# A change to a kernel

A Trainium2 kernel in raw Bass. Each change is traced through the code before it is run; then its result is given, and at the end why.

## The inputs

From the reference program:

~~~python
D_MODEL = 1024
BATCH = 1
SEQ = 256
DEPTH = 1
GLA_HEADS = 4
GLA_DK = D_MODEL // 16
GLA_DV = D_MODEL // 8
GLA_LOWRANK = 16
GLA_TAU = 16.0
GLA_CHUNK = 64
MOBA_HEADS = 4
MOBA_DH = 128
MOBA_BLOCK = 256
MOBA_TOPK = 3
MOBA_QCHUNK = 32
NUM_BUCKETS = 32
MAX_DISTANCE = 128
MAX_EXACT = NUM_BUCKETS // 2
D_FF = 2816
FFN_RES = 0.5
EPS = 1e-6
N_MOD = 9
GLA_QK_W = GLA_HEADS * GLA_DK
GLA_V_W = GLA_HEADS * GLA_DV
MOBA_W = MOBA_HEADS * MOBA_DH
IN_SIZES = (GLA_QK_W, GLA_QK_W, GLA_V_W, GLA_LOWRANK, GLA_V_W, MOBA_W, MOBA_W, MOBA_W, D_MODEL, D_MODEL)
IN_WIDTH = sum(IN_SIZES)
DEPTH_2 = 2
HEAD_DIM = 64
CONV_CH = 256
CONV_WIDTH = 3
HGRN_HEADS = 4
HGRN_DK = 64
HGRN_DV = 64
HGRN_QK = HGRN_HEADS * HGRN_DK
HGRN_WIDTH = HGRN_HEADS * HGRN_DV
CHUNK = 64
FOX_HEADS = 8
FOX_WIDTH = FOX_HEADS * HEAD_DIM
Q_BLOCK = 128
MIX_WIDTH = CONV_CH + HGRN_WIDTH + FOX_WIDTH
MIX_IN = sum(MIX_IN_SIZES)
MASK_VALUE = -1e30
_drawn_inputs = setup_inputs
def setup_inputs(seed=0):
    out = dict(first_inputs(seed))
    for name, value in second_inputs(seed + 1).items():
        if name != "x":
            out[name + "_2"] = value
    return out
def setup_inputs(seed=0):
    import zlib
    import numpy as np
    out = dict(_drawn_inputs(seed))
    spreads = {}
    factors = {'b_ada': 4.005,
     'norm_ff1': 4.383,
     'norm_mix': 2.799,
     'b_gla_lr': 5.848,
     'gla_norm': 6.442,
     'norm_ff2': 4.536,
     'ffn1_norm_2': 3.597,
     'hgrn_out_gain_2': 8.0,
     'fox_q_gain_2': 8.0,
     'fox_k_gain_2': 8.0,
     'ffn2_norm_2': 5.39}
    for name, (base, spread) in spreads.items():
        noise = np.random.default_rng([zlib.crc32(name.encode()), seed]).standard_normal(out[name].shape)
        drawn = base * np.exp(spread * noise) if base else spread * noise
        out[name] = __import__('jax').numpy.asarray(drawn.astype(out[name].dtype))
    for name, factor in factors.items():
        out[name] = (out[name] * factor).astype(out[name].dtype)
    return out
~~~

## The kernel

This version passes the check below. Parts that the changes do not touch are left out, as marked.

~~~python
from contextlib import ExitStack
import concourse.bass as bass
from concourse import mybir
import numpy as np
F32 = mybir.dt.float32
F32R = mybir.dt.float32r
U8 = mybir.dt.uint8
ALU = mybir.AluOpType
ACT = mybir.ActivationFunctionType
AX_X = mybir.AxisListType.X
P = 128
T = 256
TT = T // P
D = 1024
KD = D // P
F = 2816
KF = F // P
RING = 4
# ... lines 19 to 26 left out
EPS = 1e-6
# ... lines 28 to 42 stand in the diff
ATT_HEADS = [4, 8, 8]
ATT_DH = [128, 64, 64]
ATT_FIRST = [10, 7, 7]
LIN_DV = [128, 64, 64]
Q_AT, K_AT = 4, 6
LIN_AT = [0, 2, 2]
def chunk_columns():
# ... lines 50 to 61 left out
    for layer in (1, 2):
        ffn(2 * layer)
        add(f"in{layer}", [SLOT] * len(MIX_CHUNKS))
# ... lines 65 to 72 stand in the diff
    n = 0
    names = sorted(FIRST, key=FIRST.get)
    for name in names:
        UNIT[name] = n
# ... lines 77 to 81 left out
FOLLOWS = {"down1": "up2", "down2": "in1", "out1": "up3", "down3": "up4", "down4": "in2", "out2": "up5"}
SPLITS = ["up0", "in0", "branch", "out0", "up1", "up2", "in1", "out1", "up3", "up4", "in2", "out2", "up5"]
# ... lines 84 to 109 left out
def build(nc, a, out):
    with ExitStack() as ctx:
        ctx.enter_context(nc.allow_non_contiguous_dma(reason="two vectors of a few elements"))
        def sb(name, shape, dt=F32):
            return ctx.enter_context(nc.sbuf_tensor(name, shape, dt))
        def sem(name):
            return ctx.enter_context(nc.semaphore(name))
        raw = sb("raw", [P, RING, SLOT])
        early = ExitStack()
        ada_early = early.enter_context(nc.sbuf_tensor("ada_early", [P, KD, 2 * D], F32))
        early.close()
# ... lines 121 to 129 stand in the diff
        work = sb("work", [P, 4, T])
        silu, hid = work[:, 0:2], work[:, 2:4]
        gate_up = work[:].rearrange("p (a b) t -> p a b t", a=2)
        dec = work[:].rearrange("p (a b) t -> p a b t", a=2)
        f8 = work[0:8]
# ... lines 135 to 141 stand in the diff
        qz = in_turn[:].rearrange("p (a t) -> p a t", t=T)
        const = sb("const", [P, C_N])
        ones = sb("ones", [P, P])
        vec_a = sb("vec_a", [P, P])
# ... lines 146 to 150 left out
        eps = sb("eps", [P, 1])
# ... lines 152 to 166 left out
        st_max = sb("st_max", [P, 2, 8])
# ... lines 168 to 173 left out
        hidden = ExitStack()
        hhi = hidden.enter_context(nc.sbuf_tensor("hhi", [P, KF, T], F32R))
# ... lines 176 to 181 stand in the diff
        gat = sb("gat", [P, 20, T])
        lq, lk = gat[:, 16:18], gat[:, 18:20]
        mask_in = gat[:].rearrange("p a t -> p (a t)")[:, 0:(len(LEVELS) - 1) * P]
# ... lines 185 to 187 left out
        xqk = sb("xqk", [P, 2, 2, T])
        cross = sb("cross", [P, 4, P])
        prob = sb("prob", [P, 384])
        prob_t = sb("prob_t", [P, 384])
        psum = [ctx.enter_context(nc.psum_tensor(f"bank{i}", [P, 512], F32)) for i in range(4)]
        wide = ctx.enter_context(nc.psum_tensor("wide", [P, 1024], F32))
        ps_score = ctx.enter_context(nc.psum_tensor("ps_score", [P, 512], F32))
        ps_turn = ctx.enter_context(nc.psum_tensor("ps_turn", [P, 512], F32))
        acc = psum[0:2]
# ... lines 197 to 206 left out
        chunk_used = sem("chunk_used")
        evacuated = sem("evacuated")
# ... lines 209 to 235 left out
        uhi_ready = sem("uhi_ready")
        ulo_ready = sem("ulo_ready")
        mixed = sem("mixed")
        pe_glr, dve_glr, pe_z = sem("pe_glr"), sem("dve_glr"), sem("pe_z")
# ... lines 240 to 245 stand in the diff
        diffs, decays = sem("diffs"), sem("decays")
        xqk_ready, level_ready, level_taken = sem("xqk_ready"), sem("level_ready"), sem("level_taken")
        lin_ready, lin_taken = sem("lin_ready"), sem("lin_taken")
        lin_sq, lin_stat, lin_rms = sem("lin_sq"), sem("lin_stat"), sem("lin_rms")
        gate_sig = sem("gate_sig")
        f_ready, f_taken, f_log, negc_ready = sem("f_ready"), sem("f_taken"), sem("f_log"), sem("negc_ready")
        scores_ready, max_ready, exp_ready = sem("scores_ready"), sem("max_ready"), sem("exp_ready")
        prob_ready, prob_turned, prob_t_ready = sem("prob_ready"), sem("prob_turned"), sem("prob_t_ready")
        att_ready, att_taken = sem("att_ready"), sem("att_taken")
# ... lines 255 to 260 left out
        A_GLAN, A_BGL, A_HG, A_FQ, A_FK = 112, 113, 115, 117, 119
# ... lines 262 to 272 left out
        for at, name in ((A_HG, "hgrn_out_gain_2"), (A_FQ, "fox_q_gain_2"), (A_FK, "fox_k_gain_2")):
# ... lines 274 to 304 left out
        def next_gain(name):
            if name == "down1":
                return gain_f[:]
            return norm_gain(FOLLOWS[name])[0] if name in FOLLOWS else None
        def tiles_of(tile, m, it=0, per=0):
            if isinstance(it, int):
                return tile[:, m]
            return tile[:, bass.ds(it * per + m, 1)].rearrange("p a t -> p (a t)")
        def column(tile, m, it=0, per=0):
# ... lines 314 to 318 left out
        def kview(tile, slot, k, width):
            return tile[:, slot, 0:k * width].rearrange("p (k c) -> p k c", k=k)
        def score_bank(m, t):
            return ps_mod if m and t % 2 else ps_score
# ... lines 323 to 415 left out
        def _(pool):
# ... lines 417 to 474 left out
            def level_scale(m, l):
# ... lines 476 to 478 left out
                pool.wait_ge(decays, m * (len(LEVELS) - 1) + l + 1)
                if l >= 2:
                    pool.wait_ge(level_ready, m * len(LEVELS) + l - 1)
                nc.gpsimd.tensor_tensor(xl, halves(lk, s)[0], dl, ALU.mult)
# ... lines 483 to 489 stand in the diff
                    return vec_b[:, at:at + 1]
# ... lines 491 to 496 left out
                nc.gpsimd.tensor_tensor(y, y, b_, ALU.mult).then_inc(conv_ready, 1)
# ... lines 498 to 511 stand in the diff
                        level_diffs(m, l)
                if m:
                    conv(m)
            def affine(name, dst):
                g, b = norm_gain(name)
                i = STATS.index(name)
                for kk in range(4):
                    pool.wait_ge(scaled, 4 * i + kk + 1)
# ... lines 520 to 551 left out
        def _(act):
# ... lines 553 to 558 left out
            def split_ahead(n, it=0):
                if n + HI_LEAD < len(COLS):
                    split_hi(n + HI_LEAD, it)
            def split_u(name, ready, at):
                for kk in range(4):
                    act.wait_ge(ready, at + kk + 1)
                    nc.scalar.copy(uhi[:, 2 * kk:2 * kk + 2], u[:, 2 * kk:2 * kk + 2]).then_inc(uhi_ready, 2)
            def root_of_mean(name):
                i = STATS.index(name)
                act.wait_ge(stat, i + 1 + (i > 2))
                w = T if i < 3 else T + TT
                nc.scalar.activation(rstd[:, 0:w], ps_stat[:, 0:w], ACT.Sqrt, bias=eps[:], scale=1.0 / D).then_inc(rms, 1)
# ... lines 571 to 579 stand in the diff
                nc.scalar.activation(rstd_f, ps_stat[:, 0:T], ACT.Sqrt, bias=eps[:], scale=1.0 / D).then_inc(rms_f, 1)
                act.wait_ge(mean_f, 1)
                nc.scalar.activation(rstd[:, 0:T], sumsq_f, ACT.Sqrt, bias=eps[:], scale=1.0 / D).then_inc(rms_f, 1)
            def ffn(i):
                n0, e0 = seg(f"up{i}")
                def step(t, it=0):
                    dst = tiles_of(hhi, t, it, RING)
                    if i < 2:
                        act.wait_ge(chunk_used, it * RING + RING + n0 + t + 1)
                        nc.scalar.activation(silu[:, t % 2], acc[(e0 + t) % 2][:, 0:T], ACT.Silu).then_inc(silu_ready, 1)
# ... lines 590 to 592 left out
                    else:
# ... lines 594 to 598 left out
                        nc.scalar.copy(dst, pair[:, 1]).then_inc(hhi_ready, 1)
                up_turns(act, i, step)
                n0, e0 = seg(f"down{i}")
                g = next_gain(f"down{i}")
                def down(t, it=0):
                    split_ahead(n0 + t, it)
                    if t % 2 and g is not None:
                        gained_hi(g, e0 + t // 2, t // 2, it, 2, 2)
                with act.Fori(0, 2 * KD // RING - 1) as it:
                    for t in range(RING):
# ... lines 609 to 621 stand in the diff
                            act.wait_ge(evacuated, 2 + e0 + 1)
                        link(nc.scalar.activation(t_, z, ACT.Abs))
                        link(nc.scalar.activation(t_, t_, ACT.Exp, scale=-1.0))
                        if m:
                            link(nc.scalar.activation(gat[:, 12:14], z, ACT.Exp, scale=-1.0))
                        nc.scalar.activation(l_, t_, ACT.Ln, bias=1.0).then_inc(l_ready, 1)
                        if m:
                            for hp in range(2):
                                j = 2 * (m - 1) + hp
                                ins = nc.scalar.activation(gat[:, 14 + hp], gat[:, 12 + hp], ACT.Ln, bias=1.0,
                                                           scale=lb[:, j:j + 1])
                            ins.then_inc(l_ready, 1)
                            act.wait_ge(f_taken, m)
# ... lines 635 to 641 stand in the diff
                        c = 2 * (m - 1) + (s == K_AT + 1)
                        for half_, ps in enumerate((ps_turn, ps_score)):
                            act.wait_ge(qk_summed, 2 * c + half_ + 1)
                            link(nc.scalar.activation(qk_sq[:, 2 * half_:2 * half_ + 2],
# ... lines 646 to 698 stand in the diff
                          a["x"][0].rearrange("(a p) d -> p a d", p=P)).then_inc(x_in, 16)
# ... lines 700 to 702 left out
            nc.scalar.activation(c_act[:], vec_a[:, A_C:A_C + 8], ACT.Silu).then_inc(c_ready, 1)
            act.wait_ge(lb_in, 1)
            nc.scalar.activation(lbt[:, 4:8], lbt[:, 0:4], ACT.Exp).then_inc(lb_exp, 1)
# ... lines 706 to 731 left out
        def _(dve):
            link = Chain(dve, dve_done)
            def split_lo(n, it=0):
                cols = COLS[n]
                dve.wait_ge(hi_ready, it * RING + n + 1)
                nc.vector.tensor_tensor(wlo[:, n % RING, 0:cols], raw[:, n % RING, 0:cols],
                                        whi[:, n % RING, 0:cols].bitcast(F32), ALU.subtract).then_inc(lo_ready, 1)
            def split_ahead(n, it=0):
                if n + LO_LEAD < len(COLS):
                    split_lo(n + LO_LEAD, it)
            def split_u(name):
                q = SPLITS.index(name)
                for kk in range(4):
                    s = slice(2 * kk, 2 * kk + 2)
# ... lines 746 to 756 stand in the diff
                link(nc.vector.reciprocal(rstd[:, 0:T], rstd[:, 0:T]))
                for kk in range(4):
                    s = slice(2 * kk, 2 * kk + 2)
# ... lines 760 to 765 left out
            def scale_of(name):
                dve.wait_ge(rms, STATS.index(name) + 1)
# ... lines 768 to 899 left out
            def level_take(m, l):
                dve.wait_ge(level_ready, m * len(LEVELS) + l + 1)
                if m == 0 and l == 1:
                    dve.wait_ge(intra_clear, 1)
                if l == 0:
                    ins = nc.vector.tensor_copy(cross[:], wide[:].rearrange("p (a b c) -> p a b c", b=2, c=P)[:, :, 0])
                else:
                    ins = nc.vector.copy_predicated(intra[:], level_mask[:, l - 1].unsqueeze(1).to_broadcast([P, 8, P]),
                                                    wide[:].rearrange("p (a c) -> p a c", c=P))
                ins.then_inc(level_taken, 1)
            def softmax(m, t):
                c = sum(ATT_HEADS[:m]) + t
                st = st_max[:, t % 2]
                ps = score_bank(m, t)
                dve.wait_ge(scores_ready, c + 1)
                nc.vector.reduce_max(st[:, 0:1], ps[:, 0:P], AX_X)
                link(nc.vector.reduce_max(st[:, 1:2], ps[:, P:3 * P], AX_X))
                nc.vector.tensor_scalar(st[:, 2:4], st[:, 0:2], -1.0, None, ALU.mult).then_inc(max_ready, 1)
                dve.wait_ge(exp_ready, 2 * c + 2)
                link(nc.vector.reciprocal(st[:, 6:8], st[:, 4:6]))
                nc.vector.tensor_scalar(prob[:, 0:P], prob[:, 0:P], st[:, 6:7], None, ALU.mult)
                nc.vector.tensor_scalar(prob[:, P:3 * P], prob[:, P:3 * P], st[:, 7:8], None, ALU.mult
                                        ).then_inc(prob_ready, 1)
            def prob_take(m, t):
                c = sum(ATT_HEADS[:m]) + t
                dve.wait_ge(prob_turned, c + 1)
                nc.vector.tensor_copy(prob_t[:], ps_turn[:, 0:3 * P]).then_inc(prob_t_ready, 1)
            def att_take(m, t):
                c = sum(ATT_HEADS[:m]) + t
                dve.wait_ge(att_ready, c + 1)
                if m == 0:
                    ins = nc.vector.tensor_copy(u[:, 4 + t], ps_stat[:, T:2 * T])
                else:
                    q = slice(64 * (t % 2), 64 * (t % 2) + 64)
                    ins = nc.vector.tensor_copy(u[q, 4 + t // 2], ps_stat[q, T:2 * T])
                ins.then_inc(att_taken, 1)
# ... lines 936 to 952 left out
            def take(m, s):
# ... lines 954 to 974 left out
                elif kind == "f":
                    ins = v.tensor_tensor(dst, ps, by_token(2), ALU.mult)
                else:
# ... lines 978 to 994 stand in the diff
                                                ).then_inc(f_taken, 1)
                    if m == 0 and s == 1:
                        dve.wait_ge(pe_z, 1)
                        for hp in range(2):
# ... lines 999 to 1039 stand in the diff
                    for t in range(KD):
                        split_ahead(n0 + t)
                        ps = acc[(e0 + t) % 2]
                        dve.wait_ge(chunk_used, RING + n0 + t + 1)
                        nc.vector.tensor_tensor(u[:, t], ps[:, 0:T], gat[:, 4 + t], ALU.mult)
                        ins = nc.vector.tensor_tensor(silu[:, t % 2], ps[:, T:2 * T], gat[:, 12 + t], ALU.mult)
                        ins.then_inc(evacuated, 1)
                        dve.wait_ge(evacuated, 2 + e0 + t + 1)
                        ins = nc.vector.tensor_tensor(u[:, t], u[:, t], silu[:, t % 2], ALU.add)
                        if t % 2:
                            ins.then_inc(mixed, 1)
# ... lines 1051 to 1057 left out
                for t in range(4):
                    split_ahead(n0 + t)
                    dve.wait_ge(chunk_used, RING + n0 + t + 1)
# ... lines 1061 to 1069 left out
                                                      h[:, 2 * t:2 * t + 2], ALU.add)
# ... lines 1071 to 1078 stand in the diff
                nc.vector.memset(tile[:], value).then_inc(set_up, 1)
            dve.wait_ge(turned_a, 1)
            nc.vector.tensor_copy(vec_a[:, 0:A_ROWS], ps_score[:, 0:A_ROWS])
# ... lines 1082 to 1146 left out
            for c in range(TT * KD // 4):
                dve.wait_ge(out_turned, c + 1)
                nc.vector.tensor_copy(u[:].rearrange("p k t -> p (k t)")[:, c * 512:(c + 1) * 512],
                                      wide[:, c % 2 * 512:(c % 2 + 1) * 512]).then_inc(out_taken, 1)
        @block.tensor
        def _(pe):
            mm = nc.tensor.matmul
            def three(dst, wh, wl, xh, xl, first, last):
                mm(dst, wh, xh, start=first, stop=False)
                mm(dst, wh, xl, start=False, stop=False)
                return mm(dst, wl, xh, start=False, stop=last)
            def chunk_in(n, it=0):
# ... lines 1159 to 1177 stand in the diff
                        mm(d, uhi[:, k, c], vh[:, k], start=k == 0, stop=False)
                        mm(d, uhi[:, k, c], vl[:, k], start=False, stop=False)
                        ins = mm(d, ulo[:, k, c], vh[:, k], start=False, stop=k == KD - 1)
                return ins
# ... lines 1182 to 1201 left out
            def ffn(i):
                n0, e0 = seg(f"up{i}")
                waits = KD * SPLITS.index(f"up{i}")
                def step(t, it=0):
                    if i == 0 and t % KD == KD - 1:
# ... lines 1207 to 1214 stand in the diff
                with pe.Fori(0, 2 * KD // RING, wide_) as it:
                    for t in range(wide_ * RING):
                        if i == 0 and t == 1:
                            group_sum(2, it)
                        m, side = t // 2, t % 2
# ... lines 1220 to 1222 left out
                        if t < 2:
                            pe.wait_ge(hlo_ready, KF * i + KF // 2 * (side + 1))
# ... lines 1225 to 1267 left out
            def lin_norm(m):
                pe.wait_ge(lin_sq, m + 1)
                w = LIN_DV[m] * 4 // P
                xs = xqk[:].rearrange("p a b t -> p (a b t)")
                for j in range(w // 2):
                    ins = mm(wide[:, j * 512:(j + 1) * 512], ones[:] if m == 0 else same_head,
                             xs[:, j * 512:(j + 1) * 512], start=True, stop=True)
                ins.then_inc(lin_stat, 1)
# ... lines 1276 to 1295 left out
            def att_turn(m, t):
                c = sum(ATT_HEADS[:m]) + t
                pe.wait_ge(prob_ready, c + 1)
                if c:
                    pe.wait_ge(prob_t_ready, c)
                for j in range(3):
                    ins = nc.tensor.transpose(ps_turn[:, j * P:(j + 1) * P], prob[:, j * P:(j + 1) * P], ident)
                ins.then_inc(prob_turned, 1)
            def att_out(m, t):
                c = sum(ATT_HEADS[:m]) + t
                dh = ATT_DH[m]
                pe.wait_ge(prob_t_ready, c + 1)
                if c:
                    pe.wait_ge(att_taken, c)
                vals = [av[:, tt, t * dh:(t + 1) * dh] for tt in range(TT)]
                r = slice(0, P) if m == 0 else slice(64 * (t % 2), 64 * (t % 2) + 64)
                dst = ps_stat[r, T:2 * T]
# ... lines 1313 to 1318 stand in the diff
                    pe.wait_ge(qk_squared, 2 * c + half_ + 1)
                    mm(ps[:], same_head, qk_sq[:].rearrange("p k t -> p (k t)")[:, 512 * half_:512 * half_ + 512],
# ... lines 1321 to 1327 stand in the diff
                    for k in range(KD):
                        ins = mm(ps_stat[0:GLR_N, T:2 * T], wlr[:, k], u[:, k], start=k == 0, stop=k == KD - 1)
                    ins.then_inc(pe_glr, 1)
                else:
                    pe.wait_ge(wff_ready, 2)
# ... lines 1333 to 1371 stand in the diff
                    for t in range(KD):
                        chunk_in(n0 + t)
                        bank_free(e0 + t)
# ... lines 1375 to 1390 stand in the diff
            nc.tensor.transpose(ps_score[:, 0:A_ROWS], stage[0:A_ROWS, 0], const[0:A_ROWS, C_IDENT:C_IDENT + A_ROWS])
# ... lines 1392 to 1454 left out
~~~

## The check

Each version is built for the chip and then run in the instruction-level simulator with its race detector on. The run must end, and the outputs must be finite and agree with the reference within bounds. A version can fail by a data race, a semaphore race, a deadlock, NaN or inf, wrong values, a read of memory that it has not written, or a refusal by the build. The simulator fills memory that was never written with NaN and refuses most reads of bytes that still belong to an earlier tile.

## Change 1, to the kernel above

~~~diff
--- before.py
+++ after.py
@@ -28,15 +28,15 @@
 NEG = -1e30
 LEVELS = [128, 64, 32, 16, 8, 4, 2, 1, 0]
 MAX_EXACT, NUM_BUCKETS, MAX_DISTANCE = 16, 32, 128
-LIN_FIRST = 3
+LIN_FIRST = [3, 2, 2]
 TAU = 16.0
 GLA_CHUNKS = [("lq", 0, "f"), ("lk", 256, "f"), ("lv0", 512, "t"), ("lv1", 768, "t"),
               ("aq0", 1552, "f"), ("aq1", 1808, "f"), ("ak0", 2064, "f"), ("ak1", 2320, "f"),
               ("av0", 2576, "t"), ("av1", 2832, "t"), ("g0", 1040, "f"), ("g2", 1296, "f")] + \
              [(f"g{4 + 2 * i}", 3088 + 256 * i, "f") for i in range(8)]
 MIX_CHUNKS = [("g8", 1024, "f"), ("lq", 768, "f"), ("aq0", 1792, "f"), ("aq1", 2048, "f"),
-              ("ak0", 2304, "f"), ("ak1", 2560, "f"), ("lv0", 1280, "t"), ("av0", 2816, "t"), ("av1", 3072, "t"),
-              ("g4", 0, "f"), ("g6", 512, "f"), ("g12", 256, "f"), ("g0", 1536, "f")]
+              ("ak0", 2304, "f"), ("ak1", 2560, "f"), ("av0", 2816, "t"), ("g4", 0, "f"), ("av1", 3072, "t"),
+              ("g6", 512, "f"), ("g12", 256, "f"), ("lv0", 1280, "t"), ("g0", 1536, "f")]
 GLR_AT, GLR_N = 1024, 16
 FF_AT, FF_N = 3328, 8
 IN_CHUNKS = [GLA_CHUNKS, MIX_CHUNKS, MIX_CHUNKS]
@@ -65,8 +65,13 @@
         add(f"out{layer}", [SLOT] * 4)
         ffn(2 * layer + 1)
     return cols, first
-def mixer_steps(m):
-    return max(len(IN_CHUNKS[m]), LIN_FIRST + len(LEVELS) + 2, ATT_FIRST[m] + ATT_HEADS[m] + 3)
+def att_slot(m, s, side):
+    if m == 0:
+        return s - ATT_FIRST[m] if side else None
+    return 2 * (s - ATT_FIRST[m]) + side
+STEPS = [len(chunks) for chunks in IN_CHUNKS]
+LIN_OUT = [13, 12, 12]
+PAIRS = [[0, 1, 2, 3], [2, 3, 0, 1], [2, 3, 0, 1]]
 COLS, FIRST = chunk_columns()
 UNIT = {}
 def count_units():
@@ -121,9 +126,6 @@
         whi = sb("whi", [P, RING, SLOT], F32R)
         wlo = sb("wlo", [P, RING, SLOT], F32R)
         h = sb("h", [P, KD, T])
-        place_of_u = ExitStack()
-        uhi_2 = place_of_u.enter_context(nc.sbuf_tensor("uhi_2", [P, KD, T], F32R))
-        place_of_u.close()
         u = sb("u", [P, KD, T])
         uhi = sb("uhi", [P, KD, T], F32R)
         ulo = sb("ulo", [P, KD, T], F32R)
@@ -135,7 +137,7 @@
         glr = work[0:GLR_N, 2]
         toe_row = work[0:4, 0:2].rearrange("p a t -> p (a t)")[:, 0:384]
         place_of_in_turn = ExitStack()
-        ulo_2 = place_of_in_turn.enter_context(nc.sbuf_tensor("ulo_2", [P, KD, T], F32R))
+        mix_lo = place_of_in_turn.enter_context(nc.sbuf_tensor("mix_lo", [P, KD, T], F32R))
         place_of_in_turn.close()
         in_turn = sb("in_turn", [P, 2 * PIECE])
         ada_raw = in_turn[:].rearrange("p (a c) -> p a c", a=2)
@@ -176,6 +178,9 @@
         hlo = hidden.enter_context(nc.sbuf_tensor("hlo", [P, KF, T], F32R))
         hidden.close()
         lv = sb("lv", [P, TT, 512])
+        place_of_aq_ak = ExitStack()
+        mix_hi = place_of_aq_ak.enter_context(nc.sbuf_tensor("mix_hi", [P, KD, T], F32R))
+        place_of_aq_ak.close()
         aq = sb("aq", [P, 4, T])
         ak = sb("ak", [P, 4, T])
         av = sb("av", [P, TT, 512])
@@ -240,6 +245,7 @@
         z_ready = sem("z_ready")
         bcum_ready = sem("bcum_ready")
         conv_ready, qz_clear = sem("conv_ready"), sem("qz_clear")
+        lin_mixed = sem("lin_mixed")
         stat_f, rms_f, mean_f = sem("stat_f"), sem("rms_f"), sem("mean_f")
         l_ready = sem("l_ready")
         kexp_in, kexp_out = sem("kexp_in"), sem("kexp_out")
@@ -483,7 +489,7 @@
                 nc.gpsimd.tensor_tensor(xr, halves(lq, s)[1], dr, ALU.mult).then_inc(xqk_ready, 1)
             def conv(m):
                 x_, c_, b_, y, tmp = gat[:, 4:6], gat[:, 6:8], gat[:, 12:14], u[:, 0:2], gat[:, 10:12]
-                pool.wait_ge(evacuated, 2 + UNIT[f"in{m}"] + len(MIX_CHUNKS) - 1)
+                pool.wait_ge(evacuated, 2 + UNIT[f"in{m}"] + [name for name, _, _ in MIX_CHUNKS].index("g12") + 1)
                 link(nc.gpsimd.tensor_tensor(x_, x_, c_, ALU.mult))
                 def tap(w, hp):
                     at = B_CONV + 6 * (m - 1) + 2 * w + hp
@@ -498,14 +504,14 @@
             def mixer(m):
                 if m:
                     nc.gpsimd.memset(in_turn[:], 0.0).then_inc(qz_clear, 1)
-                for s in range(mixer_steps(m)):
+                for s in range(STEPS[m]):
                     if m == 0 and s == 2:
                         pool.wait_ge(mod_ready, 2 * (4 + 2))
                         nc.gpsimd.memset(intra[:], 0.0).then_inc(intra_clear, 1)
                     if m == 0 and s < KD - 1:
                         ada_load(5 * KD + 2 + 2 * s)
                         ada_load(5 * KD + 3 + 2 * s)
-                    l = s - LIN_FIRST
+                    l = s - LIN_FIRST[m]
                     if 1 <= l < len(LEVELS):
                         level_scale(m, l - 1)
                     if 0 <= l < len(LEVELS) - 1:
@@ -571,9 +577,9 @@
             def norm(name):
                 root_of_mean(name)
                 split_u(name, u_ready, 4 * STATS.index(name))
-            def gained_hi(g, e, k, it=0, per=0, per_e=0, dst=uhi):
+            def gained_hi(g, e, k, it=0, per=0, per_e=0):
                 act.wait_ge(evacuated, it * per_e + 2 + e + 1)
-                nc.scalar.activation(tiles_of(dst, k, it, per), tiles_of(h, k, it, per), ACT.Identity,
+                nc.scalar.activation(tiles_of(uhi, k, it, per), tiles_of(h, k, it, per), ACT.Identity,
                                      scale=column(g, k, it, per)).then_inc(uhi_ready, 1)
             def final_norms():
                 act.wait_ge(stat_f, 1)
@@ -609,13 +615,41 @@
                         down(t, it)
                 for t in range(2 * KD - RING, 2 * KD):
                     down(t)
+            def att_exp(m, t):
+                if t is None or not 0 <= t < ATT_HEADS[m]:
+                    return
+                c = sum(ATT_HEADS[:m]) + t + 1
+                act.wait_ge(max_ready, c)
+                if c > 1:
+                    act.wait_ge(prob_turned, c - 1)
+                for j, (lo, hi) in enumerate(((0, P), (P, 3 * P))):
+                    nc.scalar.activation(prob[:, lo:hi], score_bank(m, t)[:, lo:hi], ACT.Exp,
+                                         bias=st_max[:, t % 2, 2 + j:3 + j],
+                                         accum_out=st_max[:, t % 2, 4 + j:5 + j]).then_inc(exp_ready, 1)
+            def lin_root(m, xs, w):
+                act.wait_ge(lin_stat, m + 1)
+                link(nc.scalar.activation(xs, wide[:, 0:w * T].rearrange("p (k t) -> p k t", t=T), ACT.Ln, bias=eps[:],
+                                          scale=1.0 / LIN_DV[m]))
+                nc.scalar.activation(xs, xs, ACT.Exp, scale=-0.5).then_inc(lin_rms, 1)
+            def split_mixed_hi(m, pairs=range(4)):
+                for kk in pairs:
+                    if m and kk == 0:
+                        act.wait_ge(conv_ready, m)
+                    elif kk < 2:
+                        act.wait_ge(lin_mixed, m + 1)
+                    else:
+                        act.wait_ge(att_taken, sum(ATT_HEADS[:m + 1]))
+                    nc.scalar.copy(mix_hi[:, 2 * kk:2 * kk + 2], u[:, 2 * kk:2 * kk + 2]).then_inc(uhi_ready, 2)
             def mixer(m):
                 n0, e0 = seg(f"in{m}")
-                steps = len(IN_CHUNKS[m])
-                last = mixer_steps(m)
+                steps = STEPS[m]
                 z, t_, l_ = gat[:, 8:10], gat[:, 4:6], gat[:, 6:8]
-                for s in range(last):
-                    if s == 2:
+                w = LIN_DV[m] * 4 // P
+                lin = u[:, LIN_AT[m]:LIN_AT[m] + w]
+                xs = xqk[:].rearrange("p a b t -> p (a b) t")[:, 0:w]
+                ds = dec.rearrange("p a b t -> p (a b) t")[:, 0:w]
+                for s in range(steps):
+                    if s == LIN_FIRST[m] - 1:
                         if m == 0:
                             act.wait_ge(z_ready, 1)
                         else:
@@ -635,7 +669,7 @@
                             link(nc.scalar.activation(f8[:, 1], f8[:, 0], ACT.Abs))
                             link(nc.scalar.activation(f8[:, 1], f8[:, 1], ACT.Exp, scale=-1.0))
                             nc.scalar.activation(f8[:, 2], f8[:, 1], ACT.Ln, bias=1.0).then_inc(f_log, 1)
-                    if m and s == LIN_FIRST:
+                    if m and s == LIN_FIRST[m]:
                         act.wait_ge(kexp_in, m)
                         nc.scalar.activation(lk, t_, ACT.Exp, scale=-1.0).then_inc(kexp_out, 1)
                     if m and s in (Q_AT + 1, K_AT + 1):
@@ -646,53 +680,45 @@
                                                       ps[:].rearrange("p (a t) -> p a t", a=2), ACT.Ln, bias=eps[:],
                                                       scale=1.0 / ATT_DH[m]))
                         nc.scalar.activation(qk_sq[:], qk_sq[:], ACT.Exp, scale=-0.5).then_inc(qk_root, 1)
-                    l = s - LIN_FIRST
+                    l = s - LIN_FIRST[m]
                     if 0 <= l < len(LEVELS) - 1:
                         c = m * (len(LEVELS) - 1) + l + 1
                         act.wait_ge(diffs, c)
                         nc.scalar.activation(dec[:, l % 2], dec[:, l % 2], ACT.Exp,
                                              scale=1.0 / TAU if m == 0 else 1.0).then_inc(decays, 1)
-                    t = s - ATT_FIRST[m]
-                    if 0 <= t < ATT_HEADS[m]:
-                        c = sum(ATT_HEADS[:m]) + t + 1
-                        act.wait_ge(max_ready, c)
-                        act.wait_ge(prob_turned, c - 1) if c > 1 else None
-                        for j, (lo, hi) in enumerate(((0, P), (P, 3 * P))):
-                            ins = nc.scalar.activation(prob[:, lo:hi], score_bank(m, t)[:, lo:hi], ACT.Exp,
-                                                       bias=st_max[:, t % 2, 2 + j:3 + j],
-                                                       accum_out=st_max[:, t % 2, 4 + j:5 + j])
-                            ins.then_inc(exp_ready, 1)
+                    for side in range(2):
+                        att_exp(m, att_slot(m, s, side))
+                        if side == 0 and s == LIN_OUT[m] + (m == 0):
+                            act.wait_ge(lin_taken, m + 1)
+                            nc.scalar.activation(xs, lin, ACT.Square).then_inc(lin_sq, 1)
                     if s < steps:
                         split_ahead(n0 + s)
-                w = LIN_DV[m] * 4 // P
-                lin = u[:, LIN_AT[m]:LIN_AT[m] + w]
-                xs = xqk[:].rearrange("p a b t -> p (a b) t")[:, 0:w]
-                ds = dec.rearrange("p a b t -> p (a b) t")[:, 0:w]
-                act.wait_ge(lin_taken, m + 1)
-                nc.scalar.activation(xs, lin, ACT.Square).then_inc(lin_sq, 1)
-                act.wait_ge(lin_stat, m + 1)
-                link(nc.scalar.activation(xs, wide[:, 0:w * T].rearrange("p (k t) -> p k t", t=T), ACT.Ln, bias=eps[:],
-                                          scale=1.0 / LIN_DV[m]))
-                nc.scalar.activation(xs, xs, ACT.Exp, scale=-0.5).then_inc(lin_rms, 1)
-                nc.scalar.activation(ds, gat[:, 0:w], ACT.Sigmoid).then_inc(gate_sig, 1)
+                    if m == 0 and s == LIN_OUT[m] + 2:
+                        nc.scalar.activation(ds, gat[:, 0:w], ACT.Sigmoid).then_inc(gate_sig, 1)
+                        lin_root(m, xs, w)
+                    if m == 0 and s == STEPS[m] - 2:
+                        split_mixed_hi(m)
                 if m == 0:
                     nc.scalar.activation(gat[:, 4:20], gat[:, 4:20], ACT.Sigmoid).then_inc(gate_sig, 1)
-                if m:
-                    act.wait_ge(conv_ready, m)
-                split_u(f"y{m}", mixed, 4 * (m + (m > 0)))
+                else:
+                    split_mixed_hi(m, PAIRS[m][:2])
+                    act.wait_ge(evacuated, 2 + e0 + steps)
+                    nc.scalar.activation(ds, gat[:, 0:w], ACT.Sigmoid).then_inc(gate_sig, 1)
+                    split_mixed_hi(m, PAIRS[m][2:3])
+                    lin_root(m, xs, w)
+                    split_mixed_hi(m, PAIRS[m][3:])
                 if m == 0:
                     n0 = FIRST["branch"]
                     for t in range(KD):
                         split_ahead(n0 + t)
-                    act.wait_ge(chunk_used, RING + FIRST["out0"])
-                    split_u("merged", mixed, 4)
+                    split_u("merged", mixed, 0)
                 n0, e0 = seg(f"out{m}")
                 g = next_gain(f"out{m}")
                 for t in range(4):
                     split_ahead(n0 + t)
                     if g is not None:
                         for k in (2 * t, 2 * t + 1):
-                            gained_hi(g, e0 + t, k, dst=uhi_2)
+                            gained_hi(g, e0 + t, k)
             for dst, src in small_loads:
                 act.dma_start(dst, src).then_inc(small, 16)
             act.dma_start(u[:].rearrange("p k t -> p (k t)").rearrange("p (a d) -> p a d", a=TT),
@@ -746,11 +772,11 @@
                     dve.wait_ge(uhi_ready, KD * q + 2 * kk + 2)
                     nc.vector.tensor_tensor(ulo[:, s], u[:, s], uhi[:, s].bitcast(F32), ALU.subtract
                                             ).then_inc(ulo_ready, 2)
-            def gained_lo(q, g, k, it=0, per=0, hi=uhi, dst=ulo):
+            def gained_lo(q, g, k, it=0, per=0):
                 dve.wait_ge(uhi_ready, it * per + KD * q + k + 1)
-                nc.vector.scalar_tensor_tensor(out=tiles_of(dst, k, it, per), in0=tiles_of(h, k, it, per),
+                nc.vector.scalar_tensor_tensor(out=tiles_of(ulo, k, it, per), in0=tiles_of(h, k, it, per),
                                                scalar=column(g, k, it, per),
-                                               in1=tiles_of(hi, k, it, per).bitcast(F32),
+                                               in1=tiles_of(uhi, k, it, per).bitcast(F32),
                                                op0=ALU.mult, op1=ALU.subtract).then_inc(ulo_ready, 1)
             def scale_u(name):
                 dve.wait_ge(rms, STATS.index(name) + 1)
@@ -978,17 +1004,44 @@
                     for tt in range(TT):
                         ins = v.tensor_scalar(dst[:, tt], ps[:, tt], rstd[:, T + tt:T + tt + 1], None, ALU.mult)
                 ins.then_inc(evacuated, 1)
+            def att_phase(m, t):
+                if t is None:
+                    return
+                if 3 <= t < ATT_HEADS[m] + 3:
+                    att_take(m, t - 3)
+                if 2 <= t < ATT_HEADS[m] + 2:
+                    prob_take(m, t - 2)
+                if 0 <= t < ATT_HEADS[m]:
+                    softmax(m, t)
+            def lin_gate(m, lin, xs, ds):
+                at = A_GLAN if m == 0 else A_HG + m - 1
+                dve.wait_ge(gate_sig, [1, 3, 4][m])
+                link(nc.vector.tensor_tensor(ds, ds, gat[:, 0:LIN_DV[m] * 4 // P], ALU.mult))
+                dve.wait_ge(lin_rms, m + 1)
+                link(nc.vector.scalar_tensor_tensor(out=lin, in0=lin, scalar=vec_a[:, at:at + 1], in1=xs,
+                                                    op0=ALU.mult, op1=ALU.mult))
+                nc.vector.tensor_tensor(lin, lin, ds, ALU.mult).then_inc(lin_mixed, 1)
+            def split_mixed_lo(m, pairs):
+                q = SPLITS.index("branch" if m == 0 else f"out{m}")
+                for kk in pairs:
+                    c = slice(2 * kk, 2 * kk + 2)
+                    dve.wait_ge(uhi_ready, KD * q + 2 * PAIRS[m].index(kk) + 2)
+                    nc.vector.tensor_tensor(mix_lo[:, c], u[:, c], mix_hi[:, c].bitcast(F32), ALU.subtract
+                                            ).then_inc(ulo_ready, 2)
             def mixer(m):
                 n0, e0 = seg(f"in{m}")
-                steps = len(IN_CHUNKS[m])
-                for s in range(mixer_steps(m)):
+                w = LIN_DV[m] * 4 // P
+                lin = u[:, LIN_AT[m]:LIN_AT[m] + w]
+                xs = xqk[:].rearrange("p a b t -> p (a b) t")[:, 0:w]
+                ds = dec.rearrange("p a b t -> p (a b) t")[:, 0:w]
+                for s in range(STEPS[m]):
                     if m == 0 and s < KD:
                         ada_sum(5 * KD + 2 * s)
                         ada_sum(5 * KD + 2 * s + 1)
                     if m == 0 and s == 0:
                         dve.wait_ge(pe_glr, 1)
                         nc.vector.tensor_copy(glr, ps_stat[0:GLR_N, T:2 * T]).then_inc(dve_glr, 1)
-                    if m and s == 1:
+                    if m and s == 0:
                         dve.wait_ge(f_ready, m)
                         link(nc.vector.tensor_tensor(f8[:, 0], ps_score[0:8, 0:T], rstd[0:8, 0:T], ALU.mult))
                         nc.vector.tensor_scalar(f8[:, 0], f8[:, 0], fbias[:, m - 1:m], None, ALU.add
@@ -999,41 +1052,32 @@
                             ins = nc.vector.tensor_scalar(gat[:, 8 + hp], wide[:, hp * T:(hp + 1) * T],
                                                           vec_a[:, A_BGL + hp:A_BGL + hp + 1], None, ALU.add)
                         ins.then_inc(z_ready, 1)
-                    if s == LIN_FIRST:
+                    if s == LIN_FIRST[m]:
                         log_gates(m)
-                    l = s - LIN_FIRST
-                    if 2 <= l < len(LEVELS) + 2:
-                        level_take(m, l - 2)
                     if m and s in (Q_AT, K_AT):
                         dve.wait_ge(evacuated, 2 + e0 + s)
                         qk_square(m, aq if s == Q_AT else ak)
                     if m and s in (Q_AT + 1, K_AT + 1):
                         qk_norm(m, s == K_AT + 1)
-                    t = s - ATT_FIRST[m] - 1
-                    if 2 <= t < ATT_HEADS[m] + 2:
-                        att_take(m, t - 2)
-                    if 1 <= t < ATT_HEADS[m] + 1:
-                        prob_take(m, t - 1)
-                    t += 1
-                    if 0 <= t < ATT_HEADS[m]:
-                        softmax(m, t)
-                    if s < steps:
-                        split_ahead(n0 + s)
-                        take(m, s)
-                w = LIN_DV[m] * 4 // P
-                lin = u[:, LIN_AT[m]:LIN_AT[m] + w]
-                xs = xqk[:].rearrange("p a b t -> p (a b) t")[:, 0:w]
-                ds = dec.rearrange("p a b t -> p (a b) t")[:, 0:w]
-                dve.wait_ge(lin_ready, m + 1)
-                nc.vector.tensor_copy(lin, wide[:, 0:w * T].rearrange("p (k t) -> p k t", t=T)).then_inc(lin_taken, 1)
-                at = A_GLAN if m == 0 else A_HG + m - 1
-                dve.wait_ge(lin_rms, m + 1)
-                link(nc.vector.scalar_tensor_tensor(out=lin, in0=lin, scalar=vec_a[:, at:at + 1], in1=xs,
-                                                    op0=ALU.mult, op1=ALU.mult))
-                dve.wait_ge(gate_sig, [1, 3, 4][m])
-                link(nc.vector.tensor_tensor(ds, ds, gat[:, 0:w], ALU.mult))
-                nc.vector.tensor_tensor(lin, lin, ds, ALU.mult).then_inc(mixed, 4)
-                split_u("branch" if m == 0 else f"out{m}")
+                    for side in range(2):
+                        att_phase(m, att_slot(m, s, side))
+                        if side == 0 and s == LIN_OUT[m] + (m == 0):
+                            dve.wait_ge(lin_ready, m + 1)
+                            nc.vector.tensor_copy(lin, wide[:, 0:w * T].rearrange("p (k t) -> p k t", t=T)
+                                                  ).then_inc(lin_taken, 1)
+                    take(m, s)
+                    l = s - LIN_FIRST[m] - 1
+                    if 0 <= l < len(LEVELS):
+                        level_take(m, l)
+                    split_ahead(n0 + s)
+                    if m == 0 and s == LIN_OUT[m] + 2:
+                        lin_gate(m, lin, xs, ds)
+                    if m == 0 and s == STEPS[m] - 2:
+                        split_mixed_lo(m, range(4))
+                if m:
+                    split_mixed_lo(m, PAIRS[m][:3])
+                    lin_gate(m, lin, xs, ds)
+                    split_mixed_lo(m, PAIRS[m][3:])
                 if m == 0:
                     n0, e0 = seg("branch")
                     dve.wait_ge(gate_sig, 2)
@@ -1071,8 +1115,7 @@
                     ins.then_inc(evacuated, 1)
                     if m:
                         for k in (2 * t, 2 * t + 1):
-                            gained_lo(SPLITS.index(FOLLOWS[f"out{m}"]), next_gain(f"out{m}"), k,
-                                      hi=uhi_2, dst=ulo_2)
+                            gained_lo(SPLITS.index(FOLLOWS[f"out{m}"]), next_gain(f"out{m}"), k)
             dve.sem_inc(lo_ready, RING)
             dve.sem_inc(evacuated, 2)
             for tile, value in ((ones, 1.0), (eps, EPS), (zero8, 0.0), (half8, 0.5)):
@@ -1159,19 +1202,19 @@
                 pe.wait_ge(lo_ready, it * RING + RING + n + 1)
             def bank_free(e, it=0, per=1):
                 pe.wait_ge(evacuated, it * per + e + 1)
-            def feature_tiles(n, dst, tiles, width, kt, waits=None, x=(uhi, ulo)):
+            def feature_tiles(n, dst, tiles, width, kt, waits=None):
                 vh, vl = kview(whi, n % RING, KD, width), kview(wlo, n % RING, KD, width)
-                for j in range(tiles):
+                for j in tiles:
                     c = slice(j * P, (j + 1) * P)
                     for k in range(kt):
                         if waits is not None and j == 0 and k % 2 == 0:
                             pe.wait_ge(ulo_ready, waits + k + 2)
-                        ins = three(dst[:, j * T:(j + 1) * T], vh[:, k, c], vl[:, k, c], x[0][:, k], x[1][:, k],
+                        ins = three(dst[:, j * T:(j + 1) * T], vh[:, k, c], vl[:, k, c], uhi[:, k], ulo[:, k],
                                     k == 0, k == kt - 1)
                 return ins
-            def token_tiles(n, dst):
+            def token_tiles(n, dst, tiles):
                 vh, vl = kview(whi, n % RING, KD, 256), kview(wlo, n % RING, KD, 256)
-                for tt in range(TT):
+                for tt in tiles:
                     c = slice(tt * P, (tt + 1) * P)
                     for k in range(KD):
                         d = dst[:, tt * 256:(tt + 1) * 256]
@@ -1207,8 +1250,8 @@
                         group_sum(t // KD, it)
                     chunk_in(n0 + t, it)
                     bank_free(e0 + t, it, RING)
-                    feature_tiles(n0 + t, acc[(e0 + t) % 2], 2, 2 * P, KD, waits if t == 0 else None,
-                                  (uhi_2, ulo_2) if i in (3, 5) else (uhi, ulo)).then_inc(chunk_used, 1)
+                    feature_tiles(n0 + t, acc[(e0 + t) % 2], range(2), 2 * P, KD, waits if t == 0 else None
+                                  ).then_inc(chunk_used, 1)
                 up_turns(pe, i, step)
                 n0, e0 = seg(f"down{i}")
                 wide_ = 2 if i == 0 else 1
@@ -1313,6 +1356,15 @@
                 mm(dst[:, 0:P], vals[0], prob_t[:, 0:P], start=True, stop=True)
                 mm(dst[:, P:T], vals[0], prob_t[:, P:2 * P], start=True, stop=False)
                 mm(dst[:, P:T], vals[1], prob_t[:, 2 * P:3 * P], start=False, stop=True).then_inc(att_ready, 1)
+            def att_phase(m, t):
+                if t is None:
+                    return
+                if 0 <= t < ATT_HEADS[m]:
+                    att_scores(m, t)
+                if 1 <= t < ATT_HEADS[m] + 1:
+                    att_turn(m, t - 1)
+                if 2 <= t < ATT_HEADS[m] + 2:
+                    att_out(m, t - 2)
             def qk_stat(m, j):
                 c = 2 * (m - 1) + j
                 for half_, ps in enumerate((ps_turn, ps_score)):
@@ -1321,7 +1373,6 @@
                        start=True, stop=True).then_inc(qk_summed, 1)
             def mixer(m):
                 n0, e0 = seg(f"in{m}")
-                steps = len(IN_CHUNKS[m])
                 waits = KD * SPLITS.index(f"in{m}")
                 pe.wait_ge(ulo_ready, waits + KD)
                 if m == 0:
@@ -1333,39 +1384,37 @@
                     for k in range(KD):
                         ins = mm(ps_score[0:FF_N, 0:T], wff[:, m - 1, k], h[:, k], start=k == 0, stop=k == KD - 1)
                     ins.then_inc(f_ready, 1)
-                for s in range(mixer_steps(m)):
+                for s in range(STEPS[m]):
                     if m == 0 and s in (0, 4, 8):
                         group_sum(4 + s // 4)
-                    if s < steps:
-                        n = n0 + s
-                        chunk_in(n)
-                        bank_free(e0 + s)
-                        dst = acc[(e0 + s) % 2]
+                    chunk_in(n0 + s)
+                    bank_free(e0 + s)
+                    dst = acc[(e0 + s) % 2]
+                    for side in range(2):
                         if IN_CHUNKS[m][s][2] == "t":
-                            ins = token_tiles(n, dst)
+                            ins = token_tiles(n0 + s, dst, [side])
                         else:
-                            ins = feature_tiles(n, dst, 2, 256, KD)
-                        ins.then_inc(chunk_used, 1)
+                            ins = feature_tiles(n0 + s, dst, [side], 256, KD)
+                        if side:
+                            ins.then_inc(chunk_used, 1)
+                        att_phase(m, att_slot(m, s, side))
+                        if m and side == 0 and s == LIN_OUT[m]:
+                            lin_out(m)
                     if m == 0 and s == 0:
                         pe.wait_ge(dve_glr, 1)
                         for hp in range(2):
                             ins = mm(wide[:, hp * T:(hp + 1) * T], wgl[:, hp * P:(hp + 1) * P], glr,
                                      start=True, stop=True)
                         ins.then_inc(pe_z, 1)
-                    l = s - LIN_FIRST - 1
+                    if m and s in (Q_AT, K_AT):
+                        qk_stat(m, s == K_AT)
+                    l = s - LIN_FIRST[m] - 1
                     if 0 <= l < len(LEVELS):
                         level_scores(m, l)
-                    if m and s in (Q_AT, K_AT):
-                        qk_stat(m, s == K_AT)
-                    t = s - ATT_FIRST[m]
-                    if 0 <= t < ATT_HEADS[m]:
-                        att_scores(m, t)
-                    if 1 <= t < ATT_HEADS[m] + 1:
-                        att_turn(m, t - 1)
-                    if 2 <= t < ATT_HEADS[m] + 2:
-                        att_out(m, t - 2)
-                lin_out(m)
-                lin_norm(m)
+                    if m == 0 and s == LIN_OUT[m]:
+                        lin_out(m)
+                    if s == LIN_OUT[m] + (m == 0):
+                        lin_norm(m)
                 if m == 0:
                     n0, e0 = seg("branch")
                     pe.wait_ge(ulo_ready, KD * SPLITS.index("branch") + KD)
@@ -1375,16 +1424,34 @@
                         vh, vl = kview(whi, (n0 + t) % RING, KD, P), kview(wlo, (n0 + t) % RING, KD, P)
                         for j in range(2):
                             for k in range(4 * j, 4 * j + 4):
-                                ins = three(acc[(e0 + t) % 2][:, j * T:(j + 1) * T], vh[:, k], vl[:, k], uhi[:, k],
-                                            ulo[:, k], k % 4 == 0, k % 4 == 3)
+                                ins = three(acc[(e0 + t) % 2][:, j * T:(j + 1) * T], vh[:, k], vl[:, k], mix_hi[:, k],
+                                            mix_lo[:, k], k % 4 == 0, k % 4 == 3)
                         ins.then_inc(chunk_used, 1)
                 n0, e0 = seg(f"out{m}")
                 waits = KD * SPLITS.index(f"out{m}")
-                for t in range(4):
-                    chunk_in(n0 + t)
-                    bank_free(e0 + t)
-                    feature_tiles(n0 + t, acc[(e0 + t) % 2], 2, 256, KD, waits if t == 0 else None
-                                  ).then_inc(chunk_used, 1)
+                if m == 0:
+                    for t in range(4):
+                        chunk_in(n0 + t)
+                        bank_free(e0 + t)
+                        feature_tiles(n0 + t, acc[(e0 + t) % 2], range(2), 256, KD, waits if t == 0 else None
+                                      ).then_inc(chunk_used, 1)
+                    return
+                order = [k for kk in PAIRS[m] for k in (2 * kk, 2 * kk + 1)]
+                for ts, tiles in (((0, 1), order[:6]), ((0, 1), order[6:]), ((2,), order), ((3,), order)):
+                    for t in ts:
+                        if order[0] in tiles:
+                            chunk_in(n0 + t)
+                            bank_free(e0 + t)
+                        vh, vl = kview(whi, (n0 + t) % RING, KD, 256), kview(wlo, (n0 + t) % RING, KD, 256)
+                        for j in range(2):
+                            c = slice(j * P, (j + 1) * P)
+                            for k in tiles:
+                                if t == 0 and j == 0:
+                                    pe.wait_ge(ulo_ready, waits + 2 * (order.index(k) // 2) + 2)
+                                ins = three(acc[(e0 + t) % 2][:, j * T:(j + 1) * T], vh[:, k, c], vl[:, k, c],
+                                            mix_hi[:, k], mix_lo[:, k], k == order[0], k == order[-1])
+                        if order[-1] in tiles:
+                            ins.then_inc(chunk_used, 1)
             pe.sem_inc(chunk_used, RING)
             pe.wait_ge(consts, 16)
             pe.wait_ge(small, 16 * len(small_loads))
~~~

### Trace

1. Hunks in order.
 - Constants: `LIN_FIRST` becomes a list; `MIX_CHUNKS` is reordered; `att_slot`, `STEPS`, `LIN_OUT`, `PAIRS` are new.
 - Memory: `uhi_2` goes; `ulo_2` becomes `mix_lo` at the place of `in_turn`; `mix_hi` is placed over `aq` and `ak`.
 - Semaphore `lin_mixed` is added.
 - Pool: the `conv` wait follows the g12 chunk to its new index; the loop runs `STEPS[m]`.
 - Act: `att_exp`, `lin_root`, `split_mixed_hi` are new; the gains write `uhi`.
 - Dve: `att_phase`, `lin_gate`, `split_mixed_lo` are new; `level_take` and `split_ahead` follow `take`.
 - Pe: chunks split by `side`; attention sits between sides; `lin_out`/`lin_norm` move inside; branch and out for m>0 read `mix_hi`/`mix_lo`; out for m>0 runs in two passes over k for chunks 0 and 1.

2. Reordered chunks. Indices are g8 0, lq 1, aq0 2, aq1 3, ak0 4, ak1 5, av0 6, g4 7, av1 8, g6 9, g12 10, lv0 11, g0 12. Does attention read `av` before it is taken? For m>0, `att_slot` gives t=0 at s=7 side 0. `att_out(m,0)` runs at phase 2, s=8, where `bank_free(e0 + 8)` has waited for chunk 6, av0. Head 4, the first in av1, comes at phase 6, s=10, after `bank_free` covered chunk 8. Closed.

3. Attention ring. PE phase t issues scores(t), turn(t-1), out(t-2); DVE phase t does `att_take(t-3)`, `prob_take(t-2)`, `softmax(t)`. Act's `att_exp(t)` waits `max_ready` c and `prob_turned` c-1, which is turn(t-1) in the same PE phase; that needs `prob_ready` from `softmax(t-1)` and `prob_t_ready` from `prob_take(t-2)`, which DVE issues before `softmax(t)`. No cycle appears. The last take needs t=10, which is s=12 side 0; for m=0, t=6 is s=16 of 20. Both fit in `STEPS`.

4. Linear tail, m>0. At s=12 side 0, PE calls `lin_out`, DVE copies on `lin_ready` and raises `lin_taken`, and Act squares and raises `lin_sq`; PE then runs `lin_norm`. The inner waits of `lin_out` are left out. The last level is l=8 at s=11, and `level_take` follows `take` in that step, so lv0 is taken before the last `level_taken`. After the loop Act splits pairs 2 and 3 on `att_taken`, raises `gate_sig`, splits pair 0 on `conv_ready`, then `lin_root`, then pair 1 on `lin_mixed`. DVE splits the first three, then `lin_gate` waits `gate_sig` and `lin_rms` and raises `lin_mixed`. Every producer precedes its waiter. Closed.

5. Linear tail, m=0. `lin_out` is at s=13, `lin_taken`/`lin_sq`/`lin_norm` at s=14, sigmoid, `lin_root` and `lin_gate` at s=15, splits at s=18. g0 and g2 are chunks 10 and 11, and Act has already waited on `lin_taken`, which DVE issues after `take(0, 13)`. `att_taken` 4 comes at s=16. Closed.

6. Do the aliases overwrite live data? `mix_hi` is 8·T words per partition and `aq` plus `ak` are 4·T each. The first pair written is on `att_taken` for all heads when m>0. For m=0 pairs 0 and 1 go first in the list, on `lin_mixed` only, but at s=18; Act reached there after `att_exp(3)`, whose `max_ready` follows the last scores. So `aq` and `ak` are finished. `mix_lo` over `in_turn` is written after `uhi_ready`, with the last scores equally behind. The m=0 `ada_sum` calls end at s=7. Closed.

7. Is `uhi` still read when `gained_hi` now writes it? During out1 and out2 the products read `mix_hi` and `mix_lo`; the last `uhi` reads were the in-chunks, whose `evacuated` counts precede. For m=0 `next_gain("out0")` is None and "merged" is written after `mixed`, which follows the branch evacuation. `mixed` is now raised only four times, and Act waits from 0. The dropped `chunk_used` wait guarded branch reads of `uhi`, which now read `mix_hi`. Closed.

8. Side split in the mixer. The two sides of `dst` share one bank. Side 0 runs all k from start to stop before side 1 starts, so side 1's start clears bits that side 0 no longer needs. Closed.

9. The out loop for m>0. `order = [4,5,6,7,0,1,2,3]` for `PAIRS` [2,3,0,1]. Passes: `(0,1)` with `order[:6]`, `(0,1)` with `order[6:]`, then t=2 and t=3 whole. `acc = psum[0:2]`, each `[P, 512]` F32, is 2 KiB, one bank. Both j=0 (columns 0:256) and j=1 (columns 256:512) lie in that bank on all four quadrants.
 Pass 1, t=0, j=0: k=4 starts, then 5,6,7,0,1 accumulate; stop is not set. Then j=1: k=4 passes `k == order[0]`, so `start=True` into the same bank. j=0's group is still open.

10. Does that start harm columns 0:256? The Trainium skill's PSUM page states that a first matmul clears the written bits of the whole 2 KiB bank over the quadrants it writes, whatever bytes it covers, leaving data; a later matmul without the flag overwrites where the bit is clear. So after j=1's first matmul, the bits of columns 0:256 are clear. Pass 2, t=0, j=0: k=2 has `start=False`; its first product `wh·xh` overwrites the six-k partial sum, and the remaining products of k=2 and k=3 add. The result in columns 0:256 holds only k=2,3, a quarter of the contraction. j=1 keeps its bits and sums all eight. t=1 in the other bank loses its j=0 likewise. t=2 and t=3 run each j to completion and are right.

11. Could an early stop prevent pass 2? `chunk_in(n0 + 1)` is met in pass 1 before chunk 0's `chunk_used`; DVE's out loop does `split_ahead(n0 + t)` before it waits on `chunk_used`, and `bank_free(e0 + 1)` needs only earlier evacuations. The `ulo_ready` steps are `waits + 2, 4, 6`, then 8, matching the pair order. No block. All operands are finite, so no NaN arises.

12. Ranking. Output feature tiles 0 and 2 of out1 and out2 lose the attention and first-pair contributions on every schedule, since PE runs in program order. These go into the residual `h` and on to the output. No certain race or hang shows in the printed lines before that. The forecast is finite but wrong values.

Verdict before the run: it gives wrong values (chance of passing: 4 in 100).

### Result

The version failed with a data race.

~~~text
RaceCondition: Single-core race (core 0)
READ(gat) without proper synchronization with prior op WRITE(gat) which is DVE instruction #311, but this READ is only synchronized with DVE instructions through #308.
Prior Instruction I-4413 : DVE TensorScalarPtr wait:S[chunk_used]>=61 out=[dt.float32@gat_set+4096:[[5120, 128], [1, 512]]] in=[dt.float32@bank0_set:[[512, 128], [1, 512]], 1] op0=AluOpType.mult reverse0=False op1=AluOpType.bypass reverse1=False apply_transpose=False is_tensor_scalar_addr=False is_scalar_tensor_tensor=False is_tensor_tensor_scan=False negate_second_output=False  update:S[evacuated]++1
Current Instruction I-2230 : ACT Activation out=[dt.float32@gat_set+1024:[[5120, 128], [1, 4096]]] in=[dt.float32@gat_set+1024:[[5120, 128], [1, 4096]], 0, 1, 0] func=ActivationFunctionType.Sigmoid  update:S[gate_sig]++1
~~~

## Trying a fix

The prior write is DVE's take of g16: it waits for `chunk_used` 61 and fills tiles 16 and 17 of `gat`. The current read is ACT's sigmoid of `gat[:, 4:20]`; ACT is ordered only through DVE instruction #308, and the write is #311. Formerly ACT waited after its loop for `lin_taken`, which DVE raised after all twenty takes. The change moved that wait to s=14, so chunks 17, 18 and 19 are uncovered; `split_mixed_hi(0)` waits for nothing later. A repair can count all in0 evacuations immediately before the sigmoid, as the m>0 branch already does. Separately, step 10's fault is real: in the two-pass out loop, j=1's start clears j=0's open group. While j=0's sum is unfinished, j=1's first product may not carry start.

~~~diff
--- before.py
+++ after.py
@@ -700,4 +700,5 @@
                         split_mixed_hi(m)
                 if m == 0:
+                    act.wait_ge(evacuated, 2 + e0 + steps)
                     nc.scalar.activation(gat[:, 4:20], gat[:, 4:20], ACT.Sigmoid).then_inc(gate_sig, 1)
                 else:
@@ -1450,5 +1451,6 @@
                                     pe.wait_ge(ulo_ready, waits + 2 * (order.index(k) // 2) + 2)
                                 ins = three(acc[(e0 + t) % 2][:, j * T:(j + 1) * T], vh[:, k, c], vl[:, k, c],
-                                            mix_hi[:, k], mix_lo[:, k], k == order[0], k == order[-1])
+                                            mix_hi[:, k], mix_lo[:, k], j == 0 and k == order[0],
+                                            k == order[-1])
                         if order[-1] in tiles:
                             ins.then_inc(chunk_used, 1)
~~~

The wait covers the takes of g16 and g18. It cannot block: DVE reaches its twentieth take needing only splits that ACT has already issued, and waits for `gate_sig` 2 later. In the out loop j=0's start clears the whole bank's bits, so j=1's first product overwrites and later ones add in both passes. The risks are a simulator that clears less than the bank, and a further race hidden behind this one, perhaps in left-out lines. Chance of passing: 66 in 100.

The patched version stopped with an error in the simulator.

~~~text
RuntimeError: I-11440: start=False matmul into bank1 outside an open accumulation group in that PSUM bank (none started, already stopped, or the data belongs to another group): missing start=True?
~~~

### A second try, on top of the first

The first try's wait did its work: the run passed the `gat` race and stopped later. Its second edit fell short. Counting one evacuation per chunk and eight per down segment, `e0` of out1 is 135, so t=0 uses `bank1`; this is likely where I-11440 stands. There j=1's first product had `start=False` on columns 256:512, while the open group was j=0's on columns 0:256. With `start=True` it would clear j=0's bits, step 10's fault. So here each bank may, likely, hold only one open group on the same quadrants. A repair leaves j=1 out of the six-tile pass; the second pass closes j=0 with its last two k, then runs j=1 over all eight with its own start and stop.

~~~diff
--- before.py
+++ after.py
@@ -1445,12 +1445,11 @@
                             bank_free(e0 + t)
                         vh, vl = kview(whi, (n0 + t) % RING, KD, 256), kview(wlo, (n0 + t) % RING, KD, 256)
-                        for j in range(2):
+                        for j in range(2 if order[-1] in tiles else 1):
                             c = slice(j * P, (j + 1) * P)
-                            for k in tiles:
+                            for k in order if j else tiles:
                                 if t == 0 and j == 0:
                                     pe.wait_ge(ulo_ready, waits + 2 * (order.index(k) // 2) + 2)
                                 ins = three(acc[(e0 + t) % 2][:, j * T:(j + 1) * T], vh[:, k, c], vl[:, k, c],
-                                            mix_hi[:, k], mix_lo[:, k], j == 0 and k == order[0],
-                                            k == order[-1])
+                                            mix_hi[:, k], mix_lo[:, k], k == order[0], k == order[-1])
                         if order[-1] in tiles:
                             ins.then_inc(chunk_used, 1)
~~~

For chunks 0 and 1, j=0 opens in the first pass and stops in the second before j=1 starts, so neither clears bits that the other still needs. Each j adds eight k once, and `chunk_used` still rises once per chunk. j=0 of t=0 still waits for every pair before any j=1 product. The early pass keeps half of its products. What remains is a later race or an ordering fault in left-out lines. Chance of passing: 80 in 100.

The patched version passed the check.

The run confirms both hunks together; it was not run on a chip. They cure both faults. j=1's early products for t=0 and t=1 are given up. `split_mixed_hi(0)` "waits for nothing later" is false: `lin_mixed` and `att_taken` follow s=14, though neither follows the takes of s=18 and s=19. The message of I-11440 does not tell j=1's first product in pass 1 from its products after j=0's stop in pass 2, so "only one open group" was not shown; the 135 rests on left-out unit counts.

## Why change 1 failed

Before the change, Act waited for `lin_taken` after its loop, and DVE raised it after every `take` of the mixer. That late position protected the wide sigmoid without any wait of its own. The message states the rule, and the Trainium skill's architecture page does too: engines run in parallel, and unsynchronised access to the same memory is a real hazard. On a chip the sigmoid could read what tiles 16 and 17 held before (the code places `lq` there), and the raw gates could then overwrite its result (not run).

The second fault has two rules. On the chip, by the skill's PSUM page, a start clears the written bits of the whole bank over its quadrants. The simulator also demands here, of a `start=False` matmul, an open group in the bank. The first try's j=0 still stopped at `order[-1]`, before j=1's products of pass 2, which carried no start; "already stopped" fits them. "The data belongs to another group" would fit j=1's first product of pass 1, and no printed line decides between the two. The page gives `last_mm` no observable effect, so that refusal shows no wrong sum on a chip. By that page the first try's flags already gave right sums, and the second try's edit was needed only for the simulator's check. In the patched version j=0 stops before j=1 starts with its own flag.

The trace in hindsight. Step 5 went wrong. It lists "sigmoid, `lin_root` and `lin_gate` at s=15, splits at s=18" and closes, treating only the sigmoid of `gat[:, 0:w]`. No step visited the sigmoid of `gat[:, 4:20]`, nor asked what the removed post-loop wait had covered. The printed `GLA_CHUNKS` puts g16 and g18 at indices 18 and 19, after s=14, so g18 stood equally unguarded. The contrast was also printed: the `else` branch waits for `evacuated` up to `steps`, and the m=0 branch did not.

Step 12's "No certain race" is therefore false. Steps 9 and 10 name a real second fault by the PSUM page, and the patched version removes it by running j=1 whole after j=0. Whether the failing version also shows wrong values is not run: the race stopped it first, and no run kept both starts with the race cured.

To carry over. When a change moves a wait from after a loop to an iteration inside it, list every later access on that engine that the old position covered, and find for each the increment that now follows its last producer and the wait that counts it. When a change splits an accumulation into passes, follow start and stop per bank and quadrant, not per column range.
